# Moving the ck1 compression weight out of the three-slot input ring into the spare buffer, with the ring rotation, expert slot order and waits that follow

A Trainium2 kernel in raw Bass, reviewed for correctness before it was run.

## The reference

~~~python
import jax, jax.numpy as jnp
from jax import lax
import numpy as np
D_MODEL = 1024
BATCH = 1
SEQ = 256
DEPTH = 1
HEAD_DIM = 64
NSA_HEADS = 8
NSA_KV_GROUPS = 2
NSA_HPG = NSA_HEADS // NSA_KV_GROUPS
NSA_WIDTH = NSA_HEADS * HEAD_DIM
NSA_KV_COLS = NSA_KV_GROUPS * HEAD_DIM
FOX_HEADS = 8
FOX_WIDTH = FOX_HEADS * HEAD_DIM
CMP_BLOCK = 32
CMP_STRIDE = 16
CMP_HIDDEN = 256
SEL_BLOCK = 64
SEL_TOPN = 16
SEL_Q_BLOCK = 32
WINDOW = 512
Q_BLOCK = 128
N_EXPERTS = 32
TOP_K = 4
D_FF = D_MODEL
SWIGLU_LIMIT = 7.0
SWIGLU_ALPHA = 1.702
RMS_EPS = 1e-6
NEG_INF = -1e30
FORCED_SCORE = 1e9
S1 = NSA_WIDTH
S2 = S1 + 6 * NSA_KV_COLS
S3 = S2 + 3 * NSA_HEADS
S4 = S3 + 3 * FOX_WIDTH
S5 = S4 + FOX_HEADS
D_IN = S5 + 2 * D_MODEL
kernel_name = 'hybrid_nsa_fox_moe_block'
def rms_norm(x, g):
    xf = x.astype(jnp.float32)
    y = xf * lax.rsqrt(jnp.mean(xf * xf, axis=-1, keepdims=True) + RMS_EPS)
    return (y * g.astype(jnp.float32)).astype(x.dtype)
def alibi_slopes(n):
    return 2.0 ** (-8.0 * jnp.arange(1, n + 1, dtype=jnp.float32) / n)
def masked_softmax(s, mask):
    p = jax.nn.softmax(jnp.where(mask, s, NEG_INF), axis=-1)
    return jnp.where(mask, p, 0.0)
def compress(kv, pos, w1, b1, w2, b2):
    B, T, G, Dh = kv.shape
    n_cmp = (T - CMP_BLOCK) // CMP_STRIDE + 1
    idx = CMP_STRIDE * jnp.arange(n_cmp)[:, None] + jnp.arange(CMP_BLOCK)[None, :]
    blk = kv[:, idx] + pos[None, None, :, None, :]
    blk = blk.transpose(0, 1, 3, 2, 4).reshape(B, n_cmp, G, CMP_BLOCK * Dh)
    hid = jax.nn.gelu(blk @ w1 + b1)
    return hid @ w2 + b2
def nsa_mixer(q, k_c, v_c, k_s, v_s, k_w, v_w, gates):
    B, T = q.shape[:2]
    G, HPG, Dh = NSA_KV_GROUPS, NSA_HPG, HEAD_DIM
    scale = Dh ** -0.5
    qg = q.reshape(B, T, G, HPG, Dh)
    slopes = alibi_slopes(NSA_HEADS).reshape(G, HPG)
    pos = jnp.arange(T)
    n_cmp = k_c.shape[1]
    c_start = CMP_STRIDE * jnp.arange(n_cmp)
    c_end = c_start + CMP_BLOCK - 1
    dist_c = pos[:, None] - c_end[None, :]
    mask_c = dist_c >= 0
    s_c = jnp.einsum('btghd,bcgd->bghtc', qg, k_c).astype(jnp.float32) * scale \
        - slopes[:, :, None, None] * jnp.abs(dist_c)
    p_c = masked_softmax(s_c, mask_c)
    o_c = jnp.einsum('bghtc,bcgd->btghd', p_c.astype(v_c.dtype), v_c)
    n_sel = T // SEL_BLOCK
    top_n = min(SEL_TOPN, n_sel)
    j = jnp.arange(n_sel)
    lo = c_start // SEL_BLOCK
    hi = c_end // SEL_BLOCK
    overlap = ((j[None, :] == lo[:, None]) | (j[None, :] == hi[:, None])).astype(jnp.float32)
    imp = jnp.einsum('bghtc,cj->bgtj', p_c, overlap)
    t_blk = pos // SEL_BLOCK
    valid = j[None, :] <= t_blk[:, None]
    forced = (j[None, :] == 0) | (j[None, :] == t_blk[:, None]) | (j[None, :] == t_blk[:, None] - 1)
    imp = jnp.where(forced & valid, FORCED_SCORE, imp)
    imp = jnp.where(valid, imp, -1.0)
    _, sel_idx = lax.top_k(imp, top_n)
    k_sb = k_s.reshape(B, n_sel, SEL_BLOCK, G, Dh).transpose(0, 3, 1, 2, 4)
    v_sb = v_s.reshape(B, n_sel, SEL_BLOCK, G, Dh).transpose(0, 3, 1, 2, 4)
    nqs = T // SEL_Q_BLOCK
    q_sblocks = qg.reshape(B, nqs, SEL_Q_BLOCK, G, HPG, Dh).transpose(1, 0, 3, 2, 4, 5)
    idx_blocks = sel_idx.reshape(B, G, nqs, SEL_Q_BLOCK, top_n).transpose(2, 0, 1, 3, 4)
    b_ar = jnp.arange(B)[:, None, None, None]
    g_ar = jnp.arange(G)[None, :, None, None]
    n_keys = top_n * SEL_BLOCK
    def sel_block(args):
        i, q_b, idx_b = args
        kb = k_sb[b_ar, g_ar, idx_b].reshape(B, G, SEL_Q_BLOCK, n_keys, Dh)
        vb = v_sb[b_ar, g_ar, idx_b].reshape(B, G, SEL_Q_BLOCK, n_keys, Dh)
        t = i * SEL_Q_BLOCK + jnp.arange(SEL_Q_BLOCK)
        s_pos = (idx_b[..., None] * SEL_BLOCK + jnp.arange(SEL_BLOCK)).reshape(B, G, SEL_Q_BLOCK, n_keys)
        dist = t[None, None, :, None] - s_pos
        s = jnp.einsum('bgqhd,bgqkd->bghqk', q_b, kb).astype(jnp.float32) * scale \
            - slopes[None, :, :, None, None] * jnp.abs(dist)[:, :, None]
        p = masked_softmax(s, (dist >= 0)[:, :, None])
        return jnp.einsum('bghqk,bgqkd->bgqhd', p.astype(vb.dtype), vb)
    o_s = lax.map(sel_block, (jnp.arange(nqs), q_sblocks, idx_blocks))
    o_s = o_s.transpose(1, 0, 3, 2, 4, 5).reshape(B, T, G, HPG, Dh)
    nwb = T // Q_BLOCK
    span = WINDOW + Q_BLOCK
    k_pad = jnp.pad(k_w, ((0, 0), (WINDOW, 0), (0, 0), (0, 0)))
    v_pad = jnp.pad(v_w, ((0, 0), (WINDOW, 0), (0, 0), (0, 0)))
    q_wblocks = qg.reshape(B, nwb, Q_BLOCK, G, HPG, Dh).transpose(1, 0, 3, 2, 4, 5)
    def win_block(args):
        i, q_b = args
        start = i * Q_BLOCK
        kb = lax.dynamic_slice_in_dim(k_pad, start, span, axis=1)
        vb = lax.dynamic_slice_in_dim(v_pad, start, span, axis=1)
        t = start + jnp.arange(Q_BLOCK)
        s_pos = start - WINDOW + jnp.arange(span)
        dist = t[:, None] - s_pos[None, :]
        mask = (dist >= 0) & (dist < WINDOW) & (s_pos[None, :] >= 0)
        s = jnp.einsum('bgqhd,bkgd->bghqk', q_b, kb).astype(jnp.float32) * scale \
            - slopes[:, :, None, None] * jnp.abs(dist)
        p = masked_softmax(s, mask)
        return jnp.einsum('bghqk,bkgd->bgqhd', p.astype(vb.dtype), vb)
    o_w = lax.map(win_block, (jnp.arange(nwb), q_wblocks))
    o_w = o_w.transpose(1, 0, 3, 2, 4, 5).reshape(B, T, G, HPG, Dh)
    gt = gates.reshape(B, T, 3, G, HPG, 1)
    o = gt[:, :, 0] * o_c + gt[:, :, 1] * o_s + gt[:, :, 2] * o_w
    return o.reshape(B, T, NSA_WIDTH)
def fox_mixer(q, k, v, f_logit, b_forget):
    B, T, H, Dh = q.shape
    scale = Dh ** -0.5
    log_f = jax.nn.log_sigmoid((f_logit + b_forget).astype(jnp.float32))
    c_t = jnp.cumsum(log_f, axis=1).transpose(0, 2, 1)
    nqb = T // Q_BLOCK
    q_blocks = q.reshape(B, nqb, Q_BLOCK, H, Dh).transpose(1, 0, 2, 3, 4)
    c_blocks = c_t.reshape(B, H, nqb, Q_BLOCK).transpose(2, 0, 1, 3)
    s_pos = jnp.arange(T)
    def fox_block(args):
        i, q_b, c_b = args
        t = i * Q_BLOCK + jnp.arange(Q_BLOCK)
        mask = s_pos[None, :] <= t[:, None]
        s = jnp.einsum('bqhd,bkhd->bhqk', q_b, k).astype(jnp.float32) * scale \
            + (c_b[..., None] - c_t[:, :, None, :])
        p = masked_softmax(s, mask)
        return jnp.einsum('bhqk,bkhd->bqhd', p.astype(v.dtype), v)
    o = lax.map(fox_block, (jnp.arange(nqb), q_blocks, c_blocks))
    return o.transpose(1, 0, 2, 3, 4).reshape(B, T, H * Dh)
def moe_ffn(h, w_router, b_router, w_e_gate, b_e_gate, w_e_up, b_e_up, w_e_down, b_e_down):
    B, T, D = h.shape
    xt = h.reshape(B * T, D)
    logits = (xt @ w_router + b_router).astype(jnp.float32)
    top_val, top_idx = lax.top_k(logits, TOP_K)
    top_w = jax.nn.softmax(top_val, axis=-1)
    combine = jnp.sum(jax.nn.one_hot(top_idx, N_EXPERTS, dtype=jnp.float32) * top_w[..., None], axis=1)
    def expert_step(acc, args):
        wg, bg, wu, bu, wd, bd, cw = args
        g = jnp.minimum(xt @ wg + bg, SWIGLU_LIMIT)
        u = jnp.clip(xt @ wu + bu, -SWIGLU_LIMIT, SWIGLU_LIMIT)
        y = ((u + 1.0) * g * jax.nn.sigmoid(SWIGLU_ALPHA * g)) @ wd + bd
        return acc + cw[:, None].astype(y.dtype) * y, None
    acc, _ = lax.scan(expert_step, jnp.zeros_like(xt),
                      (w_e_gate, b_e_gate, w_e_up, b_e_up, w_e_down, b_e_down, combine.T))
    return acc.reshape(B, T, D)
def hybrid_layer(x, g_attn, w_in, qn_nsa, kn_cmp, kn_sel, kn_win,
                 pos_cmp_k, w_ck1, b_ck1, w_ck2, b_ck2,
                 pos_cmp_v, w_cv1, b_cv1, w_cv2, b_cv2,
                 b_nsa_gate, qn_fox, kn_fox, b_forget,
                 w_up_nsa, w_up_fox, b_merge, w_out, g_mlp,
                 w_router, b_router, w_e_gate, b_e_gate, w_e_up, b_e_up, w_e_down, b_e_down):
    B, T, _ = x.shape
    h = rms_norm(x, g_attn)
    proj = h @ w_in
    q_n, kv_n, gate_n, qkv_f, f_logit, merge_logit = jnp.split(proj, [S1, S2, S3, S4, S5], axis=-1)
    q_n = rms_norm(q_n.reshape(B, T, NSA_HEADS, HEAD_DIM), qn_nsa)
    kv_n = kv_n.reshape(B, T, 6, NSA_KV_GROUPS, HEAD_DIM)
    k_c = rms_norm(compress(kv_n[:, :, 0], pos_cmp_k, w_ck1, b_ck1, w_ck2, b_ck2), kn_cmp)
    v_c = compress(kv_n[:, :, 1], pos_cmp_v, w_cv1, b_cv1, w_cv2, b_cv2)
    k_s = rms_norm(kv_n[:, :, 2], kn_sel)
    k_w = rms_norm(kv_n[:, :, 4], kn_win)
    nsa_gates = jax.nn.sigmoid(gate_n + b_nsa_gate)
    o_nsa = nsa_mixer(q_n, k_c, v_c, k_s, kv_n[:, :, 3], k_w, kv_n[:, :, 5], nsa_gates)
    qkv_f = qkv_f.reshape(B, T, 3, FOX_HEADS, HEAD_DIM)
    o_fox = fox_mixer(rms_norm(qkv_f[:, :, 0], qn_fox), rms_norm(qkv_f[:, :, 1], kn_fox),
                      qkv_f[:, :, 2], f_logit, b_forget)
    merge = jax.nn.sigmoid(merge_logit + b_merge).reshape(B, T, 2, D_MODEL)
    y = merge[:, :, 0] * (o_nsa @ w_up_nsa) + merge[:, :, 1] * (o_fox @ w_up_fox)
    x = x + y @ w_out
    x = x + moe_ffn(rms_norm(x, g_mlp), w_router, b_router, w_e_gate, b_e_gate,
                    w_e_up, b_e_up, w_e_down, b_e_down)
    return x
def setup_inputs(seed: int = 0) -> dict:
    key = jax.random.key(seed)
    ks = iter(jax.random.split(key, 40))
    def nrm(shape, scale):
        return scale * jax.random.normal(next(ks), (DEPTH,) + shape, dtype=jnp.float32)
    def gain(n):
        return 1.0 + nrm((n,), 0.02)
    x = jax.random.normal(next(ks), (BATCH, SEQ, D_MODEL), dtype=jnp.float32)
    cmp_in = CMP_BLOCK * HEAD_DIM
    return {
        'x': x,
        'g_attn': gain(D_MODEL),
        'w_in': nrm((D_MODEL, D_IN), D_MODEL ** -0.5),
        'qn_nsa': gain(HEAD_DIM),
        'kn_cmp': gain(HEAD_DIM),
        'kn_sel': gain(HEAD_DIM),
        'kn_win': gain(HEAD_DIM),
        'pos_cmp_k': nrm((CMP_BLOCK, HEAD_DIM), 0.1),
        'w_ck1': nrm((cmp_in, CMP_HIDDEN), cmp_in ** -0.5),
        'b_ck1': nrm((CMP_HIDDEN,), 0.02),
        'w_ck2': nrm((CMP_HIDDEN, HEAD_DIM), CMP_HIDDEN ** -0.5),
        'b_ck2': nrm((HEAD_DIM,), 0.02),
        'pos_cmp_v': nrm((CMP_BLOCK, HEAD_DIM), 0.1),
        'w_cv1': nrm((cmp_in, CMP_HIDDEN), cmp_in ** -0.5),
        'b_cv1': nrm((CMP_HIDDEN,), 0.02),
        'w_cv2': nrm((CMP_HIDDEN, HEAD_DIM), CMP_HIDDEN ** -0.5),
        'b_cv2': nrm((HEAD_DIM,), 0.02),
        'b_nsa_gate': nrm((3 * NSA_HEADS,), 0.1),
        'qn_fox': gain(HEAD_DIM),
        'kn_fox': gain(HEAD_DIM),
        'b_forget': 3.0 + nrm((FOX_HEADS,), 0.5),
        'w_up_nsa': nrm((NSA_WIDTH, D_MODEL), NSA_WIDTH ** -0.5),
        'w_up_fox': nrm((FOX_WIDTH, D_MODEL), FOX_WIDTH ** -0.5),
        'b_merge': nrm((2 * D_MODEL,), 0.1),
        'w_out': nrm((D_MODEL, D_MODEL), D_MODEL ** -0.5),
        'g_mlp': gain(D_MODEL),
        'w_router': nrm((D_MODEL, N_EXPERTS), D_MODEL ** -0.5),
        'b_router': nrm((N_EXPERTS,), 0.01),
        'w_e_gate': nrm((N_EXPERTS, D_MODEL, D_FF), D_MODEL ** -0.5),
        'b_e_gate': nrm((N_EXPERTS, D_FF), 0.02),
        'w_e_up': nrm((N_EXPERTS, D_MODEL, D_FF), D_MODEL ** -0.5),
        'b_e_up': nrm((N_EXPERTS, D_FF), 0.02),
        'w_e_down': nrm((N_EXPERTS, D_FF, D_MODEL), D_FF ** -0.5),
        'b_e_down': nrm((N_EXPERTS, D_MODEL), 0.02),
    }
def reference(x, g_attn, w_in, qn_nsa, kn_cmp, kn_sel, kn_win,
              pos_cmp_k, w_ck1, b_ck1, w_ck2, b_ck2,
              pos_cmp_v, w_cv1, b_cv1, w_cv2, b_cv2,
              b_nsa_gate, qn_fox, kn_fox, b_forget,
              w_up_nsa, w_up_fox, b_merge, w_out, g_mlp,
              w_router, b_router, w_e_gate, b_e_gate, w_e_up, b_e_up, w_e_down, b_e_down):
    for l in range(DEPTH):
        x = hybrid_layer(x, g_attn[l], w_in[l], qn_nsa[l], kn_cmp[l], kn_sel[l], kn_win[l],
                         pos_cmp_k[l], w_ck1[l], b_ck1[l], w_ck2[l], b_ck2[l],
                         pos_cmp_v[l], w_cv1[l], b_cv1[l], w_cv2[l], b_cv2[l],
                         b_nsa_gate[l], qn_fox[l], kn_fox[l], b_forget[l],
                         w_up_nsa[l], w_up_fox[l], b_merge[l], w_out[l], g_mlp[l],
                         w_router[l], b_router[l], w_e_gate[l], b_e_gate[l], w_e_up[l], b_e_up[l],
                         w_e_down[l], b_e_down[l])
    return x
_drawn_inputs = setup_inputs
def setup_inputs(seed=0):
    import zlib
    import numpy as np
    out = dict(_drawn_inputs(seed))
    spreads = {}
    factors = {'qn_nsa': 2.913,
     'kn_cmp': 7.623,
     'kn_sel': 8.0,
     'kn_win': 8.0,
     'pos_cmp_k': 3.123,
     'b_ck1': 8.0,
     'b_ck2': 8.0,
     'b_cv1': 4.861,
     'b_cv2': 2.867,
     'qn_fox': 8.0,
     'kn_fox': 2.852,
     'b_e_gate': 6.345,
     'b_e_up': 8.0,
     'b_e_down': 6.006}
    for name, (base, spread) in spreads.items():
        noise = np.random.default_rng([zlib.crc32(name.encode()), seed]).standard_normal(out[name].shape)
        drawn = base * np.exp(spread * noise) if base else spread * noise
        out[name] = __import__('jax').numpy.asarray(drawn.astype(out[name].dtype))
    for name, factor in factors.items():
        out[name] = (out[name] * factor).astype(out[name].dtype)
    return out
~~~

## The kernel before

This version passed the check below.

Parts that the change does not touch are left out, as marked.

~~~python
import itertools
from contextlib import ExitStack
import concourse.bass as bass
from concourse import mybir
ALU = mybir.AluOpType
ACT = mybir.ActivationFunctionType
F32 = mybir.dt.float32
F32R = mybir.dt.float32r
I32 = mybir.dt.int32
AX = mybir.AxisListType
P = 128
T = 256
NT = T // P
D = 1024
KD = D // P
DH = 64
DE = DH + 1
HN = 8
G = 2
HF = 8
NC = 16
CMP_BLOCK, CMP_STRIDE = 32, 16
E = 32
C = 64
ROUNDS = T // C
TOPK = 4
EPS = 1e-6
NEG = -1e30
SCALE = DH ** -0.5
LIMIT, SWISH = 7.0, 1.702
RING = (3, 4, 5)
EX_ORDER = (7, 3, 6, 4, 5, 0, 1, 2)
EX_SLOTS = len(EX_ORDER)
IN_HEADS = EX_SLOTS
STEPS = 4
SLOPES = [2.0 ** (-8.0 * (h + 1) / HN) for h in range(HN)]
C_Q, C_KV = 0, 512
C_KW, C_GATE = 1024, 1280
C_FQ, C_FK, C_FV, C_FL, C_MERGE = 1304, 1816, 2328, 2840, 2848
R_GA, R_GM, R_PK, R_PV, R_BK1, R_BV1, R_BM = 0, 8, 16, 32, 48, 50, 52
R_QN, R_KC, R_KS, R_KW, R_QF, R_KF, R_ALL = 68, 69, 70, 71, 72, 73, 74
B_GATE, B_CK2, B_CV2, B_ROUTER, B_ALL = 0, 32, 96, 160, 192
def build(nc, a, out):
    with ExitStack() as ctx:
        def sb(name, shape, dt=F32):
            return ctx.enter_context(nc.sbuf_tensor(name, shape, dt))
        def sem(name):
            return ctx.enter_context(nc.semaphore(name))
        banks = [ctx.enter_context(nc.psum_tensor(f"bank{i}", [P, 512], F32)) for i in range(4)]
        bank45 = ctx.enter_context(nc.psum_tensor("bank45", [P, 2, 512], F32))
        bank67 = ctx.enter_context(nc.psum_tensor("bank67", [P, 2, 512], F32))
        PJ = [banks[0], banks[1]]
        S = [banks[2], banks[3]]
        TB = [bank45[:, 0, :], bank45[:, 1, :]]
        OB = [bank67[:, 0, :], bank67[:, 1, :]]
        LAST_BANKS = [[[banks[2], banks[3]], TB], [OB, [banks[0], banks[1]]]]
        LAST_DOWN = [banks[1], banks[0]]
        POOL_ADDS = [(0, 1, 1), (1, 0, 1)]
        PROJ = [bank67[:, 0, :], bank67[:, 1, :], banks[2], banks[3]] + [banks[0], banks[1]] * 4
        LIFT = [banks[0], banks[1], banks[2], banks[3], bank67[:, 0, :], bank67[:, 1, :], banks[0], banks[1]]
        FIRST_BANKS = [banks[2], banks[0], bank67[:, 0, :], bank45[:, 0, :]]
        LOGITS = [banks[0], banks[2]]
        LAST_TURN = [TB[0], banks[2]]
        with ExitStack() as parts:
            w_hi, w_lo = (parts.enter_context(nc.sbuf_tensor(n, [P, KD, 512], F32R)) for n in ("w_hi", "w_lo"))
            hT_hi, hT_lo = (parts.enter_context(nc.sbuf_tensor(n, [P, KD, T], F32R)) for n in ("hT_hi", "hT_lo"))
        ring = sb("ring", [P, EX_SLOTS, 4096])
        spare = sb("spare", [P, 2, 4096])
        x = sb("x", [P, NT, D])
        with ExitStack() as parts:
            oT_hi = parts.enter_context(nc.sbuf_tensor("oT_hi", [P, 4, 2, T], F32R))
        xn = sb("xn", [P, NT, D])
        rows = ring[:, 7, :]
        with ExitStack() as parts:
            oT_lo = parts.enter_context(nc.sbuf_tensor("oT_lo", [P, 4, 2, T], F32R))
        with ExitStack() as parts:
            parts.enter_context(nc.sbuf_tensor("expert_rows", [P, 1536], F32))
            bias_parts = parts.enter_context(nc.sbuf_tensor("bias_parts", [P, 2, 512], F32R))
        OT_PLACE = (0, 3, 1, 2)
        heads = sb("heads", [P, 7200])
        hT = heads[:, 4096:6144].rearrange("p (k t) -> p k t", t=T)
        e_bias = heads[:, 2048:3072].rearrange("p (m n) -> p m n", m=2)
        late = ring[:, 6, :]
        work = sb("work", [P, 2304])
        vrow = rows[0:R_ALL, 3712:3712 + P]
# ... lines 86 to 99 left out
        small = sb("small", [P, 760])
        route = heads[:, 5632:5632 + (ROUNDS * E + 2 * STEPS) * 4]
        in_tile = sb("in_tile", [P, NT * E])
        round_off = sb("round_off", [P, ROUNDS])
# ... lines 104 to 125 left out
        def feat(off, n):
            return heads[0:DE, off:off + n * T].rearrange("p (h t) -> p h t", t=T)
        qT = heads[:, 0:1024].rearrange("p (i t) -> p i t", t=T)
        ksT, kwT = heads[:, 1024:1280], heads[:, 1280:1536]
        fqT, fkT = feat(3072, HF), feat(5120, HF)
        yT_hi, yT_lo = hT_hi, hT_lo
        def hb(off, n=512):
            return heads[:, off:off + n]
        hflat_x = heads[:, 0:2048]
        ex_lead = [hflat_x[:, 512 * i:512 * i + 512].rearrange("p (k s) -> p k s", s=2 * C) for i in range(2)]
        ex_tail = hflat_x[:, 1024:1536].rearrange("p (k s) -> p k s", s=2 * C)
# ... lines 137 to 139 left out
        e_hT = hb(5120).rearrange("p (k h s) -> p k h s", h=2, s=C)
        b_down = heads[0:E, 6176:7200]
        bias_hi = oT_hi[:, 0:2].rearrange("p a b t -> p (a b t)").rearrange("p (m n) -> p m n", m=2)
        sq = [work[:, 512 * i:512 * i + 512] for i in range(2)]
# ... lines 144 to 165 left out
        b_router = sm_(E)
        now = sm_(16)
        slopes = sm_(HN)
        assert cur[0] <= 760
        hid = late[:, 3072:3200].rearrange("p (v c n) -> p v c n", v=2, c=2)
        hid_a, hid_b = late[:, 3200:3328], late[:, 3328:3456]
        ck64 = late[0:NC, 3456:3456 + G * DH]
        ck_sq = late[0:NC, 3600:3728]
        vc16 = late[0:NC, 3728:3856]
        kcT = late[:, 3856:3856 + NC]
        spread = late[0:NC, 3904:3904 + P]
        brow = late[0:1, 1856:1856 + B_ALL]
        cp = work[:, 1024:1280]
        cpT = work[:, 1280:1536].rearrange("p (t q) -> p t q", t=NT)
        tmp_up = work[:, 0:T]
        equal = work[:, 256:320].rearrange("p (t e) -> p t e", t=NT)
        count = work[:, 320:384].rearrange("p (t e) -> p t e", t=NT)
        chosen = work[:, 384:448].rearrange("p (t e) -> p t e", t=NT)
        comb = work[:, 448:512].rearrange("p (t e) -> p t e", t=NT)
        hot = work[:, 1536:1792].rearrange("p (t u s) -> p t u s", t=NT, u=2)
        hotw = work[:, 640:896].rearrange("p (t u s) -> p t u s", t=NT, u=2)
        hotT = work[:, 896:1152].rearrange("p (t q) -> p t q", t=NT)
        last_hotT = work[:, 1152:1408].rearrange("p (t q) -> p t q", t=NT)
        by_pool = [hb(2560 + 256 * i, 256) for i in range(2)]
        combT = work[0:E, 1152:1408].rearrange("p (t q) -> p t q", t=NT)
        logits = work[:, 1472:1536].rearrange("p (t e) -> p t e", t=NT)
        x_in = [sem(f"x_in{t}") for t in range(NT)]
        vec_in, small_in, ebias_in, bdown_in, out_sent = map(sem, (
            "vec_in", "small_in", "ebias_in", "bdown_in", "out_sent"))
        gain_rows_in, kv_lead_in, w_c2_in, w_r_in = map(sem, ("gain_rows_in", "kv_lead_in", "w_c2_in", "w_r_in"))
        gain_turned, gain_kept = sem("gain_turned"), sem("gain_kept")
        ring_in = [sem(f"ring_in{i}") for i in range(EX_SLOTS)] + [sem("in_heads")]
        spare_in = [sem(f"spare_in{i}") for i in range(2)]
        second_in, quarter_done = [sem(f"second_half_in{i}") for i in range(3)], sem("first_quarter_done")
        vrow_set, pool_step, consts_made = map(sem, ("vrow_set", "pool_step", "consts_made"))
        mean_made, inv_made = sem("mean_made"), sem("inv_made")
        order_made = sem("order_made")
        v_step, a_step, v_loop_step = sem("vector_step"), sem("scalar_step"), sem("vector_loop_step")
        vec_turned, vec_kept = sem("vec_turned"), sem("vec_kept")
        xn_made, xn_turned, hT_made = sem("xn_made"), sem("xn_turned"), sem("hT_made")
        hT_hi_made, hT_lo_made = sem("hT_hi_made"), sem("hT_lo_made")
        hi_made, chunk_used = sem("hi_made"), sem("chunk_used")
        lo_made, lo_made_v = sem("low_made_by_gpsimd"), sem("low_made_by_vector")
        proj_done, proj_read_a, proj_read_v = sem("proj_done"), sem("proj_read_a"), sem("proj_read_v")
        gates_kept, gates_tanh, f_abs, f_exp, f_ln, f_neg = map(sem, (
            "gates_kept", "gates_tanh", "f_abs", "f_exp", "f_ln", "f_neg"))
        f_summed, f_placed = sem("f_summed"), sem("f_placed")
        kv_turned, blk_made, hid_done, hid_in, hid_tanh, hid_made, hid_rows, hid_turned = map(sem, (
            "kv_turned", "blk_made", "hid_done", "hid_in", "hid_tanh", "hid_made", "hid_rows", "hid_turned"))
        ck_done, ck_kept, ck_turned, ck_ready = map(sem, ("ck_done", "ck_kept", "ck_turned", "ck_ready"))
        turned, kept_a, kept_v = sem("turned"), sem("kept_a"), sem("kept_v")
        cs_done, cs_max, cs_exp, cp_made, cp_turned, cpT_made = map(sem, (
            "cs_done", "cs_max", "cs_exp", "cp_made", "cp_turned", "cpT_made"))
        s_done, s_max, p_made, p_scaled, p_turned, pT_made, o_done = map(sem, (
            "s_done", "s_max", "p_made", "p_scaled", "p_turned", "pT_made", "o_done"))
        merge_done, merge_made = sem("merge_done"), sem("merge_made")
        oT_hi_made, oT_lo_made, up_done, y_made, yT_hi_made, yT_lo_made, out_used, out_done = map(sem, (
            "oT_hi_made", "oT_lo_made", "up_done", "y_made", "yT_hi_made", "yT_lo_made", "out_used",
            "out_done"))
        squared, xn_ready, summed, lg_moved, lg_exp, comb_made = map(sem, ("squared", "xn_ready", "summed", "lg_moved", "lg_exp", "comb_made"))
        lg_done, sel_made, pos_done, route_made, comb_turned, combT_made = map(sem, (
            "lg_done", "sel_made", "pos_done", "route_made", "comb_turned", "combT_made"))
        hot_made, gathered, ex_made = sem("hot_made"), sem("gathered"), sem("ex_made")
# ... lines 229 to 244 left out
        WIDE = [([q_tok[:, t, i] for t in range(NT)], qT[:, i, :], scaled[:, 16 + i:17 + i]) for i in range(4)] \
            + [([k[:, t] for t in range(NT)], kT, gain_of(row)) for k, kT, row in ((ks_tok, ksT, R_KS), (kw_tok, kwT, R_KW))]
        N_WIDE = len(WIDE)
        UNITS = [(fk_tok, fkT, 2 * i, gain_of(R_KF)) for i in range(4)] \
            + [(fq_tok, fqT, 2 * i, scaled[:, 20:21]) for i in range(4)]
        N_UNITS = N_WIDE + len(UNITS)
        PAIRS = 12
        EARLY = 4
        INVERTED = [rr[:, 0:1], rr[:, 1:2]] + [rrq[:, 0:G]] * 4 + [rrq] * 5 + [ck_r[0:NC, :], rrq] \
            + [rr[:, 0:1], rr[:, 1:2]]
        N_INV = len(INVERTED)
        CHAIN = 2
        block = ctx.enter_context(nc.Block())
        w_in = a["w_in"][0].rearrange("(k p) n -> p k n", p=P)
        def in_cols(c0, n):
            return [(w_in[:, :, c0:c0 + n], 0, n)]
        BLOCKS = [
            ("kv", in_cols(C_KV, 512), 8, 512),
            ("kw", in_cols(C_KW, 280) + [(w_in[:, :, C_FL:C_FL + 8], 280, 8)], 8, 288),
            ("q", in_cols(C_Q, 512), 8, 512),
            ("ck1", [(a["w_ck1"][0].rearrange("(m p) n -> p m n", p=P), 0, 256)], 16, 256),
            ("cv1", [(a["w_cv1"][0].rearrange("(m p) n -> p m n", p=P), 0, 256)], 16, 256),
            ("fk", in_cols(C_FK, 512), 8, 512),
            ("fq", in_cols(C_FQ, 512), 8, 512),
            ("fv", in_cols(C_FV, 512), 8, 512),
        ] + [(f"merge{i}", in_cols(C_MERGE + 512 * i, 512), 8, 512) for i in range(4)] + [
            ("up_nsa", [(a["w_up_nsa"][0].rearrange("(u k d) n -> u d k n", u=G, d=DH)[u], 0, 1024) for u in range(G)], 4, 1024),
            ("up_fox", [(a["w_up_fox"][0].rearrange("(k p) n -> p k n", p=P), 0, 1024)], 4, 1024),
            ("out0", [(a["w_out"][0].rearrange("(k p) n -> p k n", p=P)[:, 0:4, :], 0, 1024)], 4, 1024),
            ("out1", [(a["w_out"][0].rearrange("(k p) n -> p k n", p=P)[:, 4:8, :], 0, 1024)], 4, 1024),
        ]
        BY_HALVES = [0, 1]
        in_ring = [b[0] for b in BLOCKS if b[0] != "cv1"]
        slot_of = {name: RING[i % len(RING)] for i, name in enumerate(in_ring)}
        slot_of["cv1"] = IN_HEADS
        view, arrives, n_in = {}, {}, [0] * (EX_SLOTS + 1)
        for name, pieces, k, n in BLOCKS:
            s = slot_of[name]
            place = heads if s == IN_HEADS else ring[:, s, :]
            view[name] = place[:, 0:k * n].rearrange("p (k n) -> p k n", k=k)
            n_in[s] += 16 * len(pieces)
            arrives[name] = (s, n_in[s])
        for s in BY_HALVES:
            n_in[s] += 16
        SPLIT = ["kv", "kw", "q", "fk", "fq", "fv"]
        N_SPLIT = KD * len(SPLIT)
        MERGE, UP, OUT, N_PIECES = N_SPLIT, N_SPLIT + 16, N_SPLIT + 16 + KD, N_SPLIT + 16 + 2 * KD
        LOW_BY_VECTOR = [j for j in range(N_SPLIT) if j % 2 or (j >= KD and j % KD == 6)] + [OUT + j for j in range(3, KD)]
        LOW_BY_GPSIMD = [j for j in range(N_PIECES) if j not in LOW_BY_VECTOR]
        def low_of(j):
            if j in LOW_BY_VECTOR:
                return (lo_made_v, LOW_BY_VECTOR.index(j) + 1)
            return (lo_made, LOW_BY_GPSIMD.index(j) + 1)
        def low_done(j):
            return low_of(j - 1)
        def block_low_done(b):
            mine = range(KD * b, KD * b + KD)
            return [low_of(max(j for j in mine if j in LOW_BY_GPSIMD)), low_of(max(j for j in mine if j in LOW_BY_VECTOR))]
        freed = {name: block_low_done(b) for b, name in enumerate(SPLIT)}
        freed["ck1"] = [(hid_done, 1)]
        freed |= {f"merge{i}": [low_done(MERGE + 4 * i + 4)] for i in range(4)}
        freed |= {"up_nsa": [low_done(OUT)], "up_fox": [low_done(OUT)]}
        assert [EX_ORDER[5], EX_ORDER[6]] == BY_HALVES
        ex_freed = [[(turned, N_UNITS)], [low_done(OUT)], [(y_made, KD)], [low_done(OUT + 3), low_done(OUT + 4)],
                    [low_done(OUT + 7), low_done(OUT + 8)]] + [[(out_done, 2)]] * 3
        def quarter(j):
            q = (j - N_SPLIT) % 4
            return slice(P * q, P * q + P)
        def split_piece(j):
            if j < MERGE:
                name, k = SPLIT[j // KD], j % KD
                n = view[name].shape[2]
                return [(view[name][:, k, :], (k, slice(0, n)))], [name]
            q = quarter(j)
            if j < UP:
                name, c = f"merge{(j - MERGE) // 4}", (j - MERGE) % 4
                return [(view[name][:, :, P * c:P * c + P], (slice(0, KD), q))], [name]
            if j < OUT:
                c = j - UP
                return [(view[name][:, :, P * c:P * c + P], (slice(4 * m, 4 * m + 4), q))
                        for m, name in enumerate(("up_nsa", "up_fox"))], ["up_nsa", "up_fox"]
            kk = j - OUT
            name = f"out{kk // 4}"
            return [(view[name][:, kk % 4, :].rearrange("p (a b) -> p a b", b=P), (slice(0, KD), q))], [name]
        def keep_low(eng, vec, j, made):
            eng.wait_ge(hi_made, j + 1)
            for w, (k, n) in split_piece(j)[0]:
                last = vec.tensor_tensor(w_lo[:, k, n], w, w_hi[:, k, n], ALU.subtract)
            last.then_inc(made, 1)
        def wait_block(eng, name):
            s, v = arrives[name]
            eng.wait_ge(ring_in[s], v)
        BODY = [("gate", 0, 0), ("down", 0, 1), ("down", 1, 1), ("gate", 1, 0), ("up", 0, 0), ("up", 1, 0)]
        LAST_BODY = [("gate", 0, 0), ("gate", 1, 0), ("up", 0, 0), ("up", 1, 0), ("down", 0, 1), ("down", 1, 1)]
        HEAD = [("gate", 0), ("up", 0), ("gate", 1), ("up", 1)]
        def ex_place(m, h, u, first=False):
            if first:
                return HEAD.index((m, h))
            i = [(bm, bh) for bm, bh, _ in BODY].index((m, h))
            return len(BODY) * (u + BODY[i][2]) - 2 + i
        LEFT_OUT = [ex_place("gate", h, 0) for h in range(2)]
        def left_out(place):
            return sum(place > left and (place - left) % EX_SLOTS == 0 for left in LEFT_OUT)
        fills = len(BODY) * STEPS // EX_SLOTS
        ex_src = {"gate": "w_e_gate", "up": "w_e_up", "down": "w_e_down"}
        def col(ap, n):
            return ap.unsqueeze(2).to_broadcast([ap.shape[0], ap.shape[1], n])
        @block.sync
        def _(sp):
            for t in range(NT):
                sp.dma_start(x[:, t, :], a["x"][0, P * t:P * t + P, :]).then_inc(x_in[t], 16)
            def load(name, pieces):
                for u, (src, c0, w) in enumerate(pieces):
                    part = slice(DH * u, DH * u + DH) if name == "up_nsa" else slice(0, P)
                    sp.dma_start(view[name][part, :, c0:c0 + w], src).then_inc(ring_in[slot_of[name]], 16)
            sp.wait_ge(vrow_set, 1)
            sp.dma_start(vrow[R_GA:R_GA + 8, :], a["g_attn"][0].rearrange("(r n) -> r n", r=8)).then_inc(gain_rows_in, 16)
            sp.dma_start(view["kv"][:, 0:4, :], w_in[:, 0:4, C_KV:C_KV + 512]).then_inc(kv_lead_in, 16)
            sp.dma_start(view["kv"][:, 4:8, :], w_in[:, 4:8, C_KV:C_KV + 512]).then_inc(ring_in[slot_of["kv"]], 16)
            for c0, w, name in ((B_GATE, 24, "b_nsa_gate"), (B_GATE + 24, 8, "b_forget"), (B_CK2, DH, "b_ck2"),
                                (B_CV2, DH, "b_cv2"), (B_ROUTER, E, "b_router")):
# ... lines 366 to 373 left out
            for r0, name in ((R_PK, "pos_cmp_k"), (R_PV, "pos_cmp_v")):
                sp.dma_start(vrow[r0:r0 + 16, :], a[name][0].rearrange("(r u) d -> r (u d)", u=2)).then_inc(vec_in, 16)
            load("kw", BLOCKS[1][1])
            load("q", BLOCKS[2][1])
            def load_late():
                sp.dma_start(w_c2[:, 0, :, :], a["w_ck2"][0].rearrange("(c p) n -> p c n", p=P)).then_inc(w_c2_in, 16)
# ... lines 380 to 383 left out
            def source(m, h, e):
                src = a[ex_src[m]][0, bass.ds(e, 1)] if not isinstance(e, int) else a[ex_src[m]][0, e:e + 1]
                return src.rearrange("o (h p k) n -> h p (o k n)", h=2, p=P)[h]
            def load_half(m, h, e, place):
                s = EX_ORDER[place % EX_SLOTS]
                sp.dma_start(ring[:, s, :], source(m, h, e)).then_inc(ring_in[s], 16)
            def load_part(m, h, e, place, i):
                s = EX_ORDER[place % EX_SLOTS]
                part = slice(2048 * i, 2048 * i + 2048)
                sp.dma_start(ring[:, s, part], source(m, h, e)[:, part]).then_inc(ring_in[s], 16)
            def load_quarters(h):
                s = EX_ORDER[ex_place("down", h, STEPS - 1) % EX_SLOTS]
                for i in range(2):
                    part = slice(2048 * i, 2048 * i + 2048)
                    sp.dma_start(ring[:, s, part], source("down", h, E - 1)[:, part]).then_inc((ring_in[s], last_in[h])[i], 16)
            def load_by_halves():
                for h in range(2):
                    sp.wait_ge(last_half, 1)
                    load_part("down", h, 0, ex_place("down", h, 0), 0)
                for h in range(2):
                    sp.wait_ge(out_done, 2)
                    load_part("down", h, 0, ex_place("down", h, 0), 1)
            def load_as_used(m, h, e, place):
                n = place - EX_SLOTS
                of, half = HEAD[n]
                user = ((half_done, mat_done)[half][of], 1)
                sp.wait_ge(quarter_done, n + 1)
                load_part(m, h, e, place, 0)
                sp.wait_ge(*user)
                sp.dma_start(ring[:, EX_ORDER[n], 2048:4096], source(m, h, e)[:, 2048:4096]).then_inc(second_in[n], 16)
            def load_spares():
                for h in range(2):
                    sp.dma_start(spare[:, h, :], source("gate", h, E - STEPS)).then_inc(spare_in[h], 16)
            def expert_head(first, end):
                for m, h in HEAD[first:end]:
                    sp.wait_ge(vrow_set, 1)
                    for user in ex_freed[ex_place(m, h, 0, True)]:
                        sp.wait_ge(*user)
                    load_half(m, h, 0, ex_place(m, h, 0, True))
            def expert_body(base, u, last=False, body=BODY):
                it = base + u
                if isinstance(it, int):
                    e, e_before, now, prev = it, it - 1, it, it - 1
                else:
                    e = sp.snap(sp.to_reg(it & (E - 1)), min_val=0, max_val=E - 1)
                    e_before = sp.snap(sp.to_reg((it - 1) & (E - 1)), min_val=0, max_val=E - 1)
                    now, prev = sp.to_reg(it), sp.to_reg(it - 1)
                freed_by = [(half_done["up"], prev), (mat_done["up"], prev), (half_done["gate"], now),
                            (half_done["down"], prev), (mat_done["down"], prev), (mat_done["gate"], now)]
                for i, (m, h, back) in enumerate(body):
                    if last and m == "gate":
                        continue
                    place = len(BODY) * u - 2 + i
                    first = isinstance(it, int) and it == 1
                    if first and m == "down":
                        if h == 0:
                            load_by_halves()
                        continue
                    if isinstance(it, int) and place - EX_SLOTS in range(len(second_in)):
                        load_as_used(m, h, e, place)
                        continue
                    if first and place < EX_SLOTS:
                        for user in ex_freed[place]:
                            sp.wait_ge(*user)
                    else:
                        sp.wait_ge(*freed_by[i])
                    if body is LAST_BODY and (m, h) == ("up", 1):
                        s = EX_ORDER[place % EX_SLOTS]
                        sp.dma_start(ring[:, s, 0:1024 * 3], source(m, h, E - 1)[:, 0:1024 * 3]).then_inc(ring_in[s], 16)
                    else:
                        load_half(m, h, e_before if back else e, place)
            for i, (name, pieces, k, n) in enumerate(BLOCKS):
                if name == "up_nsa":
                    load_spares()
                    expert_head(0, 1)
                if name == "cv1":
                    sp.wait_ge(squared, NT)
                elif name == "out1":
                    sp.wait_ge(o_done, 2)
                    for half in range(2):
                        o = 1024 * 3 + 512 * half
                        sp.dma_start(kept_row[half], source("up", 1, E - 1)[:, o:o + 512]).then_inc(kept_in, 16)
                if name != "cv1" and in_ring.index(name) >= len(RING):
                    for user in freed[in_ring[in_ring.index(name) - len(RING)]]:
                        sp.wait_ge(*user)
                if name not in ("kv", "kw", "q"):
                    load(name, pieces)
                if name == "fq":
                    load_late()
                if name == "fv":
                    for q in range(4):
                        for m, bias in enumerate(("b_e_gate", "b_e_up")):
                            sp.dma_start(e_bias[E * q:E * q + E, m, :],
                                         a[bias][0][:, 512 * (q // 2):512 * (q // 2) + 512]).then_inc(ebias_in, 16)
            expert_head(1, len(HEAD))
            for u in range(1, STEPS):
                expert_body(0, u)
            with sp.Fori(STEPS, E - STEPS, STEPS) as base:
                for u in range(STEPS):
                    expert_body(base, u)
            sp.wait_ge(route_made, 1)
            total = sp.value_load(total_i[0:1, 0:1], min_val=E, max_val=ROUNDS * E)
            last_step = sp.value_load(total_i[0:1, 1:2], min_val=E - 1, max_val=ROUNDS * E - 1)
            more = sp.value_load(total_i[0:1, 2:3], min_val=0, max_val=ROUNDS * E - E)
            last_base = sp.snap(sp.to_reg(more + (E - STEPS)), min_val=E - STEPS, max_val=ROUNDS * E - STEPS)
            with sp.If(total > E):
                with sp.Fori(E - STEPS, last_base, STEPS) as base:
                    for u in range(STEPS):
                        expert_body(base, u)
            for u in range(STEPS):
                expert_body(last_base, u, u == 0, LAST_BODY if u == STEPS - 1 else BODY)
            sp.wait_ge(mat_done["up"], last_step)
            load_quarters(0)
            sp.wait_ge(half_done["gate"], total)
# ... lines 498 to 510 left out
        def _(pool):
# ... lines 512 to 567 left out
            for j in LOW_BY_GPSIMD:
                b, k = j // KD, j % KD
                if 2 <= b < len(SPLIT) and k == 0:
                    invert()
                keep_low(pool, nc.gpsimd, j, lo_made)
                if 1 <= b < len(SPLIT) and k == 4:
                    if b in (1, 5):
                        invert()
# ... lines 576 to 584 left out
        def _(act):
# ... lines 586 to 592 left out
            for t in range(NT):
                act.wait_ge(x_in[t], 16)
                square_rows(t, heads[:, 2048 + D * t:2048 + D * t + D])
            def keep_high(j):
                parts, names = split_piece(j)
# ... lines 598 to 606 left out
            def keep_high_lead(k):
                act.wait_ge(kv_lead_in, 16)
                nc.scalar.activation(w_hi[:, k, :], view["kv"][:, k, :], ACT.Copy).then_inc(hi_made, 1)
            keep_high_tile(0, 0)
            keep_high_lead(0)
# ... lines 612 to 745 left out
            def expert(it, first, ends=False):
                if not first:
                    keep_hot(it)
                    if not ends:
                        keep_y(it)
                act.wait_ge(g_made, it + 1)
# ... lines 752 to 774 left out
        def _(dve):
# ... lines 776 to 880 left out
            keep_low_chunks(3, (6, 7))
            dve.wait_ge(hid_done, 1)
            nc.vector.tensor_copy(hid_a, S[0][:, 0:P]).then_inc(hid_rows, 1)
            scale_q(1)
# ... lines 885 to 1076 left out
            def choose(t):
# ... lines 1078 to 1088 left out
                nc.vector.tensor_tensor(chosen[:, t, :], above[:, t, :], count[:, t, :], ALU.add).then_inc(sel_made, 1)
            def place(t):
                dve.wait_ge(pos_done, t + 1)
                step(nc.vector.scalar_tensor_tensor(out=above[:, t, :], in0=TB[t][:, 0:E], scalar=1.0, in1=chosen[:, t, :],
# ... lines 1093 to 1107 left out
            dve.wait_ge(sel_made, 2)
            place(0)
            place(1)
            nc.vector.tensor_tensor(lg[:, :, :], logits, top8[:, :, 0:1].to_broadcast([P, NT, E]), ALU.subtract).then_inc(lg_moved, 1)
            dve.wait_ge(gain_in, 16)
# ... lines 1113 to 1139 left out
            def expert(it, u, first, ends=False):
# ... lines 1141 to 1147 left out
                chain(nc.vector.tensor_copy(now.rearrange("p (s j) -> p s j", j=4), rcols))
                if not first:
                    keep_hT(it)
                if not first and not ends:
                    keep_x(it, u)
                if u % 2 == 0:
                    for t in range(NT):
# ... lines 1155 to 1157 left out
                        last.then_inc(hot_made, 1)
                if not first:
                    dve.wait_ge(hotw_turned, it)
                for t in range(NT):
                    last = nc.vector.tensor_scalar(hotw[:, t, :, :], slot_no[:, :].unsqueeze(1).to_broadcast([P, 2, C]),
                                                   now[:, t:t + 1], now[:, 2 + t:3 + t], ALU.is_equal, ALU.mult)
                last.then_inc(hotw_made, 1)
                if not first and not ends:
                    next_sel(it, u)
                dve.wait_ge(mat_done["gate"], it + 1)
                nc.vector.tensor_scalar(e_g, banks[1][:, :], LIMIT, None, ALU.min).then_inc(g_made, 1)
                if not first and not ends:
                    add_rows(it - 1)
                dve.wait_ge(mat_done["up"], it + 1)
# ... lines 1172 to 1243 left out
        def _(pe):
# ... lines 1245 to 1341 left out
            pe.wait_ge(proj_read_v, 4)
            wait_block(pe, "ck1")
            wait_block(pe, "cv1")
            for m in range(16):
                for v, name in enumerate(("ck1", "cv1")):
                    for c in range(2):
                        lo = 64 * v + 32 * c
                        last = mm(S[0][lo:lo + 32, 0:P], blk[v][:, m, :, :].rearrange("p g i -> p (g i)"),
                                  view[name][:, m, P * c:P * c + P], start=(m == 0), stop=(m == 15))
            last.then_inc(hid_done, 1)
            project(6, "fk", 512)
            pe.wait_ge(hid_rows, 1)
# ... lines 1354 to 1557 left out
            def first_bias(n=1, bank=banks[1]):
                for _ in range(n):
                    mm(bank[:, :], e_sel[:, 0, :], bias_parts[:, 0, :], start=True, stop=bank is not banks[1])
            pe.wait_ge(summed, 2)
            turn_sums(1, 0)
# ... lines 1563 to 1594 left out
            def gather(n, half, newest, bank=banks[0]):
# ... lines 1596 to 1602 left out
                last.then_inc(gathered, 1)
            def product(m, h, bank, lhs, it, base, u, first=False, in_last=False, place=None):
                place = ex_place(m, h, u, first) if place is None else place
                if in_last and place in LEFT_OUT:
                    pe.wait_ge(spare_in[h], 16)
                    w = spare[:, h, :].rearrange("p (k n) -> p k n", k=4)
                else:
                    s, nth = EX_ORDER[place % EX_SLOTS], place // EX_SLOTS + 1 - (left_out(place) if in_last else 0)
                    pe.wait_ge(ring_in[s], n_in[s] + 16 * nth + base * (16 * fills // STEPS))
                    w = ring[:, s, :].rearrange("p (k n) -> p k n", k=4)
                if h == 0 and m != "down" and not (first and m == "gate"):
                    pe.wait_ge(sel_ready, it + 1)
                    mm(bank[:, :], e_sel[:, u % 2, :], bias_parts[:, (m == "up") * 1, :], start=True, stop=False)
                for k in range(4):
                    kk = 4 * h + k
                    if not first and isinstance(base, int) and k == 2 and place - EX_SLOTS in range(len(second_in)):
                        pe.wait_ge(second_in[place - EX_SLOTS], 16)
                    if first and m == "gate":
                        pe.wait_ge(first_rows, kk // 2 + 1)
# ... lines 1622 to 1630 left out
            def scatter(i, t, biases=False):
# ... lines 1632 to 1634 left out
                if t == 0:
                    pe.wait_ge(y_kept, i + 1)
                    pe.wait_ge(hotT_made, i + 1)
                    if not (isinstance(i, int) and i == 0):
                        pe.wait_ge(rows_added, i * 2)
                for h in range(2):
                    if t == 1:
                        pe.wait_ge(added, i * 2 + h + 1)
                    if biases:
                        mm(bank67[:, h, :], combT[:, t, :], b_down[:, 512 * h:512 * h + 512], start=True, stop=False)
                    mm(bank67[:, h, :], hotT[C * h:C * h + C, t, :], e_y[C * h:C * h + C, :], start=not biases, stop=True).then_inc(spread_done, 1)
            def x_of(u):
                c = C * (u % 2)
# ... lines 1648 to 1712 left out
            def last_piece(i):
                m, h, back = LAST_BODY[i]
                bank, rows = {"gate": (banks[1], x_of(u)), "up": (banks[2], x_of(u)), "down": (banks[3], h_of)}[m]
                product(m, h, bank, rows, it - back if back else it, last_base, u - back, False, True, len(BODY) * u - 2 + i)
            pe.wait_ge(g_made, it)
            last_piece(0)
# ... lines 1719 to 1733 left out
            for h in range(2):
                place = ex_place("down", h, STEPS - 1)
                s, nth = EX_ORDER[place % EX_SLOTS], place // EX_SLOTS + 1 - left_out(place)
                w_last.append((s, n_in[s] + 16 * nth + last_base * (16 * fills // STEPS)))
            def last_product(h, k, c):
                w = ring[:, w_last[h][0], :].rearrange("p (k n) -> p k n", k=4)
                for half in range(2):
                    o = 512 * half + 256 * c
# ... lines 1742 to 1744 left out
            for h in range(2):
                pe.wait_ge(ring_in[w_last[h][0]], w_last[h][1])
                if h == 0:
                    pe.wait_ge(ehT_made, total + 1)
# ... lines 1749 to 1770 left out
_INS = ['x', 'g_attn', 'w_in', 'qn_nsa', 'kn_cmp', 'kn_sel', 'kn_win', 'pos_cmp_k', 'w_ck1', 'b_ck1', 'w_ck2', 'b_ck2',
# ... lines 1772 to 1774 left out
def kernel(**inputs):
# ... lines 1776 to 1781 left out
    for name in _INS:
        v = _np.ascontiguousarray(inputs[name])
        arrays[f"in_{name}_dram"] = v
        args[name] = nc.dram_tensor(f"in_{name}_dram", v.shape, _mybir.dt.from_np(v.dtype), kind="ExternalInput").ap()
    out = nc.dram_tensor("out_0_dram", inputs["x"].shape, _mybir.dt.float32, kind="ExternalOutput").ap()
# ... lines 1787 to 1790 left out
~~~

## The change

The three-slot input ring is the bottleneck of the early weight loads, and `ck1` holds one slot until the compression matmuls end. The change places `ck1` in `spare[:, 0, :]`, idle until the last experts' gate weights arrive, so that `ck1` loads at once and `fk`, `fq` and `fv` each arrive one ring turn earlier. `EX_ORDER` is permuted to match the new slots of `up_fox`, `out0` and `out1`. The wait on `hid_done` moves to `load_spares`, the next writer of the buffer.

~~~diff
--- before.py
+++ after.py
@@ -28,11 +28,11 @@
 NEG = -1e30
 SCALE = DH ** -0.5
 LIMIT, SWISH = 7.0, 1.702
 RING = (3, 4, 5)
-EX_ORDER = (7, 3, 6, 4, 5, 0, 1, 2)
+EX_ORDER = (7, 5, 6, 3, 4, 0, 1, 2)
 EX_SLOTS = len(EX_ORDER)
-IN_HEADS = EX_SLOTS
+IN_HEADS, IN_SPARE = EX_SLOTS, EX_SLOTS + 1
 STEPS = 4
 SLOPES = [2.0 ** (-8.0 * (h + 1) / HN) for h in range(HN)]
 C_Q, C_KV = 0, 512
 C_KW, C_GATE = 1024, 1280
@@ -193,9 +193,9 @@
         vec_in, small_in, ebias_in, bdown_in, out_sent = map(sem, (
             "vec_in", "small_in", "ebias_in", "bdown_in", "out_sent"))
         gain_rows_in, kv_lead_in, w_c2_in, w_r_in = map(sem, ("gain_rows_in", "kv_lead_in", "w_c2_in", "w_r_in"))
         gain_turned, gain_kept = sem("gain_turned"), sem("gain_kept")
-        ring_in = [sem(f"ring_in{i}") for i in range(EX_SLOTS)] + [sem("in_heads")]
+        ring_in = [sem(f"ring_in{i}") for i in range(EX_SLOTS)] + [sem("in_heads"), sem("in_spare")]
         spare_in = [sem(f"spare_in{i}") for i in range(2)]
         second_in, quarter_done = [sem(f"second_half_in{i}") for i in range(3)], sem("first_quarter_done")
         vrow_set, pool_step, consts_made = map(sem, ("vrow_set", "pool_step", "consts_made"))
         mean_made, inv_made = sem("mean_made"), sem("inv_made")
@@ -273,15 +273,15 @@
             ("out0", [(a["w_out"][0].rearrange("(k p) n -> p k n", p=P)[:, 0:4, :], 0, 1024)], 4, 1024),
             ("out1", [(a["w_out"][0].rearrange("(k p) n -> p k n", p=P)[:, 4:8, :], 0, 1024)], 4, 1024),
         ]
         BY_HALVES = [0, 1]
-        in_ring = [b[0] for b in BLOCKS if b[0] != "cv1"]
+        in_ring = [b[0] for b in BLOCKS if b[0] not in ("ck1", "cv1")]
         slot_of = {name: RING[i % len(RING)] for i, name in enumerate(in_ring)}
-        slot_of["cv1"] = IN_HEADS
-        view, arrives, n_in = {}, {}, [0] * (EX_SLOTS + 1)
+        slot_of["cv1"], slot_of["ck1"] = IN_HEADS, IN_SPARE
+        view, arrives, n_in = {}, {}, [0] * (EX_SLOTS + 2)
         for name, pieces, k, n in BLOCKS:
             s = slot_of[name]
-            place = heads if s == IN_HEADS else ring[:, s, :]
+            place = heads if s == IN_HEADS else spare[:, 0, :] if s == IN_SPARE else ring[:, s, :]
             view[name] = place[:, 0:k * n].rearrange("p (k n) -> p k n", k=k)
             n_in[s] += 16 * len(pieces)
             arrives[name] = (s, n_in[s])
         for s in BY_HALVES:
@@ -300,9 +300,8 @@
         def block_low_done(b):
             mine = range(KD * b, KD * b + KD)
             return [low_of(max(j for j in mine if j in LOW_BY_GPSIMD)), low_of(max(j for j in mine if j in LOW_BY_VECTOR))]
         freed = {name: block_low_done(b) for b, name in enumerate(SPLIT)}
-        freed["ck1"] = [(hid_done, 1)]
         freed |= {f"merge{i}": [low_done(MERGE + 4 * i + 4)] for i in range(4)}
         freed |= {"up_nsa": [low_done(OUT)], "up_fox": [low_done(OUT)]}
         assert [EX_ORDER[5], EX_ORDER[6]] == BY_HALVES
         ex_freed = [[(turned, N_UNITS)], [low_done(OUT)], [(y_made, KD)], [low_done(OUT + 3), low_done(OUT + 4)],
@@ -411,8 +410,9 @@
                 load_part(m, h, e, place, 0)
                 sp.wait_ge(*user)
                 sp.dma_start(ring[:, EX_ORDER[n], 2048:4096], source(m, h, e)[:, 2048:4096]).then_inc(second_in[n], 16)
             def load_spares():
+                sp.wait_ge(hid_done, 1)
                 for h in range(2):
                     sp.dma_start(spare[:, h, :], source("gate", h, E - STEPS)).then_inc(spare_in[h], 16)
             def expert_head(first, end):
                 for m, h in HEAD[first:end]:
@@ -462,9 +462,9 @@
                     sp.wait_ge(o_done, 2)
                     for half in range(2):
                         o = 1024 * 3 + 512 * half
                         sp.dma_start(kept_row[half], source("up", 1, E - 1)[:, o:o + 512]).then_inc(kept_in, 16)
-                if name != "cv1" and in_ring.index(name) >= len(RING):
+                if name in in_ring and in_ring.index(name) >= len(RING):
                     for user in freed[in_ring[in_ring.index(name) - len(RING)]]:
                         sp.wait_ge(*user)
                 if name not in ("kv", "kw", "q"):
                     load(name, pieces)
~~~

## The check

The check is the build for the chip, then a run in the instruction-level simulator with its race detector on. The run must end, and the outputs must be finite and agree with the reference within bounds. The ways it can end:

A. it passes
B. a data race: two accesses to the same memory (SBUF, PSUM or DRAM) that nothing orders, a PSUM bank conflict among them
C. a semaphore race: a wait that different increments can meet, or an increment or clear that is not ordered with a wait and can change what the wait sees
D. deadlock or hang: instructions wait on each other for ever, whether the build finds the cycle, the simulator stops, or the run times out
E. NaN or inf turns up in an output or on the way
F. wrong values: finite, but they differ from the reference by more than the check allows
G. a read of memory that was never written or still holds another tile's data, or an access out of bounds
H. the build refuses the kernel: no space, an operand or instruction that the hardware rules do not allow, or a check of the builder such as low-precision accumulation
I. the chip stops the program with an error

## The review, before the run

**Ring rotation.** `in_ring` is now kv, kw, q, fk, fq, fv, merge0–3, up_nsa, up_fox, out0, out1, over slots 3, 4, 5. So `up_fox` is in slot 5, `out0` in 3 and `out1` in 4.
- `EX_ORDER = (7, 5, 6, 3, 4, 0, 1, 2)` pairs place 1 with slot 5 and `low_done(OUT)`. Place 3 gets slot 3 with `OUT+3`/`OUT+4`, and place 4 gets slot 4 with `OUT+7`/`OUT+8`. All three match.
- From `merge0` on, each block waits for the same predecessor as before. `fk` now waits for kv, `fq` for kw and `fv` for q, which are the true former owners of their slots. Safe for the ring slots.

**Counts.** `n_in` and `ring_in` both grow to ten entries. `ck1` arrives as `(9, 16)` on `in_spare`, which receives one DMA of 16. `LEFT_OUT` and `second_in` go by place, and `w_last` takes its slot through `EX_ORDER`. Safe.

**The spare buffer.** `ck1` needs 16·256 = 4096 columns, exactly `spare[:, 0, :]`. PE reads it before `last.then_inc(hid_done, 1)`. `load_spares` now starts with `sp.wait_ge(hid_done, 1)`, so the gate weights cannot overwrite it. `hid_done` does not depend on `up_nsa`, so the wait closes no cycle.

**Heads: the least trusted place.** `cv1` still has `IN_HEADS`, so its view is `heads[:, 0:4096]`. PE reads it in the same loop as `ck1`, through `view[name][:, m, P * c:P * c + P]`. The expert bias tile is `e_bias = heads[:, 2048:3072]`, which is rows m = 8 to 11 of `cv1` on all 128 partitions. SP writes that tile in the `if name == "fv":` branch, and the branch has no wait of its own.

Before the change, `fv` was `in_ring[6]` and waited for `freed[in_ring[3]]`, which was `freed["ck1"] = [(hid_done, 1)]`. That wait was nominally for slot 3. It also ordered the last PE read of `cv1` before the eight `e_bias` DMAs.

After the change, `fv` is `in_ring[5]` and waits for `freed["q"]`, the low parts of block 2. Those are complete before `hid_done`:
- `project(6, "fk", 512)` follows the compression loop in PE order, so q's two projections (4 and 5) come before it. They consume the q low parts.
- DVE runs `keep_low_chunks(3, (6, 7))`, already the next block's low parts, before `dve.wait_ge(hid_done, 1)`.

So `freed["q"]` implies nothing about the reads of `cv1`. The new wait in `load_spares` comes only at `up_nsa`, long after the bias DMAs were issued. The wait for `squared` before `cv1` orders only the earlier scratch use of `heads`.

Two pairs are therefore unordered: PE's `cv1` reads against the `e_bias` writes, and the `cv1` DMA write against the `e_bias` DMA writes. SP never waits for `ring_in[IN_HEADS]`. Both DMAs come from SP, but the Trainium skill's page "DMA: Bandwidth & Descriptors" says that sharing a queue does not order the writes of two DMAs. If a bias lands after `cv1` and before PE reads it, the value compression multiplies by biases and `v_c` is wrong. The race detector should object before any output is compared.

**load_late.** It follows `fq`, whose wait went from q's low parts to kw's. Its destinations are partly left out, so a second lost ordering there is possible and would be of the same kind.

**Other letters.** Shapes and dtypes of the moved weight are unchanged, and the matmul slices are the same. One more semaphore and no more SBUF are used. No numerics change except through the overwrite.

Chances: A 6%, B 85%, C 1%, D 2%, E 1%, F 3%, G 1%, H 1%, I 0%.

Forecast: B.

## The result

The version failed with a data race.

~~~text
RaceCondition: Single-core race (core 0)
WRITE(heads) without proper synchronization with prior op WRITE(heads) that updates in_heads to 16, but this WRITE only waited on in_heads >= 0. Both are SDMA packets (numbered per (queue, engine) ring, over the whole run, in the order their producers registered them): prior is packets on HWDGE queue of SP (qSPDynamicHW) engines 0,1,2,3,4,5,6,7,8,9,10,11,12,13,14,15 (#26 on engine 0); current is packets on HWDGE queue of SP (qSPDynamicHW) engines 0,1,2,3,4,5,6,7,8,9,10,11,12,13,14,15 (#34 on engine 0): the two DMAs spray these bytes over their engines differently (or the simulator does not kno [cut]
Prior Instruction I-80 :  SP DMACopy wait:S[squared]>=2 out=[dt.float32@heads_set:[[7200, 128], [256, 16], [1, 256]]] in=[dt.float32@in_w_cv1_dram_set:[[256, 128], [32768, 16], [1, 256]]] queue=qSPDynamicHW mode=Copy oob_is_err=True cce_op=AluOpType.bypass single_packet=False ant_dge_precooked=True  update:S[in_heads]+=16
Current Instruction I-94 :  SP DMACopy out=[dt.float32@heads_set+2048:[[7200, 32], [1, 512]]] in=[dt.float32@in_b_e_gate_dram_set:[[1024, 32], [1, 512]]] queue=qSPDynamicHW mode=Copy oob_is_err=True cce_op=AluOpType.bypass single_packet=False ant_dge_precooked=True  update:S[ebias_in]+=16
~~~

## The repair

A later version passed the same check. Against the failing version:

~~~diff
--- before.py
+++ after.py
@@ -465,18 +465,19 @@
                         sp.dma_start(kept_row[half], source("up", 1, E - 1)[:, o:o + 512]).then_inc(kept_in, 16)
                 if name in in_ring and in_ring.index(name) >= len(RING):
                     for user in freed[in_ring[in_ring.index(name) - len(RING)]]:
                         sp.wait_ge(*user)
                 if name not in ("kv", "kw", "q"):
                     load(name, pieces)
                 if name == "fq":
                     load_late()
                 if name == "fv":
+                    sp.wait_ge(hid_done, 1)
                     for q in range(4):
                         for m, bias in enumerate(("b_e_gate", "b_e_up")):
                             sp.dma_start(e_bias[E * q:E * q + E, m, :],
                                          a[bias][0][:, 512 * (q // 2):512 * (q // 2) + 512]).then_inc(ebias_in, 16)
             expert_head(1, len(HEAD))
             for u in range(1, STEPS):
                 expert_body(0, u)
             with sp.Fori(STEPS, E - STEPS, STEPS) as base:
                 for u in range(STEPS):
~~~

## Why

**What was lost.** `cv1` is loaded into `heads`: its slot is `IN_HEADS`, so its view is `heads[:, 0:4096]`, sixteen rows of 256 columns. The expert bias tile `e_bias = heads[:, 2048:3072]` covers rows 8 to 11 of that view. The eight bias DMAs are issued in the `if name == "fv":` branch, which has no wait of its own.

In the passing version, the order came from a wait that named another buffer. `fv` stood at index 6 of `in_ring`, so it waited for `freed[in_ring[3]]`. That was `freed["ck1"] = [(hid_done, 1)]`.

PE raises `hid_done` on the last compression matmul, and before those matmuls it runs `wait_block(pe, "cv1")`. When SP had seen `hid_done`, the `cv1` DMA had landed and PE had finished reading it.

The change removes `ck1` from `in_ring`. `fv` moves to index 5 and waits for `freed["q"]`, the low parts of block 2. Those come from GpSimd and the Vector engine working on q's ring slot, and the message shows that they imply no arrival of `cv1`. The line `freed["ck1"] = [(hid_done, 1)]` is deleted, and its replacement in `load_spares` runs only at `up_nsa`, after the bias DMAs.

**The message.** The prior instruction, I-80, is the `cv1` DMA: 128 partitions by 16 by 256, waiting on `squared` and adding 16 to `in_heads`. The current one, I-94, writes 32 partitions by 512 columns from column 2048, with `b_e_gate` as source. It is the first bias DMA (q = 0, m = 0), and it lands on rows 8 and 9 of `cv1`. "only waited on in_heads >= 0" says that no wait of SP up to that point implied the `cv1` arrival.

Both DMAs go through SP's queue. The message says that this may not help: the two spray the bytes over their engines differently, or a further alternative that is cut off in the print.

**The repair.** The single added line is `sp.wait_ge(hid_done, 1)`, placed before the bias DMAs. It restores the former order: `cv1` arrival, PE's wait, the last matmul, `hid_done`, bias writes. It orders the bias writes after both the `cv1` write and PE's reads of `cv1`, so it is a cure and does not merely quiet the detector.

It stands after `load(name, pieces)`, so the `fv` weight itself is still issued under `freed["q"]` alone. It closes no cycle: SP has issued `ck1` and `cv1` earlier in the same loop, and the repaired version passed.

The new `EX_ORDER`, the `IN_SPARE` slot and the wait in `load_spares` are the same in the failing and the passing version. Taking `ck1` out of the ring is what removed the order, but none of these three had to be altered to restore it. After the repair, the wait in `load_spares` is already met, since SP passes the new wait first.

`load_late`, called after `fq`, also now starts under an earlier wait than before. The passing run has it before the new wait, so the check finds no race there.

**Not settled.** The run stopped at the write against write. Whether the detector would also have flagged PE's reads of `cv1` against the bias writes is not shown, though the code leaves that pair unordered too. Neither is it shown what values the failing order would have produced, nor what the change or the added wait does to run time.

## On a chip

Harm is possible on a chip: a bias row landing after `cv1` has landed and before PE has read it corrupts the value compression, and a `cv1` write landing after the bias corrupts the expert biases, with no error raised. This rests on the code and on the Trainium skill's page "DMA: Bandwidth & Descriptors", by which DMAs from one queue are not ordered in their writes; how often the timing would expose it was not run.

## The review in hindsight

The review was right in letter and cause. The deciding step was to ask what the old wait had covered beyond its own slot: "That wait was nominally for slot 3. It also ordered the last PE read of `cv1` before the eight `e_bias` DMAs." It computed the overlap as rows 8 to 11, found that `fv` now waits for `freed["q"]`, and saw that `load_spares` comes too late.

It named both unordered pairs. The tool stopped at the second, the `cv1` write against the bias write, and the review had given the right reason: SP never waits for `ring_in[IN_HEADS]`, and a shared queue does not order two writes.

One argument rests partly on lines left out. "Those are complete before `hid_done`" leans on q being projections 4 and 5, whose lines are not printed. The step was needed, though: that `freed["q"]` counts low parts of a different buffer does not settle the matter, since the old wait for `ck1`'s slot also named a different buffer and did imply the `cv1` arrival. The printed `project(6, "fk", 512)` after the compression loop and `keep_low_chunks(3, (6, 7))` before the wait on `hid_done` support it, and the message's "only waited on in_heads >= 0" agrees.

The suspicion about `load_late` was rightly left open; the repaired version, which keeps that call where it was, passed.

## What to carry to other kernels

When a buffer leaves a rotation, list every instruction that ran behind its old wait, not only the next user of its slot, and check whether another buffer was ordered by that wait by accident. Where two tiles share one allocation, as `cv1` and `e_bias` share `heads`, give the later writer its own wait, and check that it covers the earlier tile's write and every reader of that tile. Issuing both DMAs from one engine is no substitute for that wait.
